# A change to a kernel

A Trainium2 kernel in raw Bass. Each change is traced through the code before it is run; then its result is given, and at the end why.

## The inputs

From the reference program:

~~~python
D_MODEL = 1024
BATCH = 1
SEQ = 256
DEPTH = 1
HEAD_DIM = 64
D_MIX = D_MODEL
MOBA_HEADS = 8
MOBA_BLOCK = 256
MOBA_TOPK = 3
DIFF_HEADS = 4
DIFF_V_DIM = 2 * HEAD_DIM
Q_BLOCK = 128
MOBA_W = MOBA_HEADS * HEAD_DIM
DIFF_QK_W = DIFF_HEADS * 2 * HEAD_DIM
DIFF_V_W = DIFF_HEADS * DIFF_V_DIM
PROJ_COLS = 3 * MOBA_W + 2 * DIFF_QK_W + DIFF_V_W
SPLITS = (MOBA_W, 2 * MOBA_W, 3 * MOBA_W, 3 * MOBA_W + DIFF_QK_W, 3 * MOBA_W + 2 * DIFF_QK_W)
PEER_HEADS = 8
PEER_N_KEYS = 128
PEER_N_EXPERTS = PEER_N_KEYS * PEER_N_KEYS
PEER_D_QUERY = 256
PEER_D_HALF = PEER_D_QUERY // 2
PEER_TOPK = 16
PEER_CHUNK = 128
RMS_EPS = 1e-6
kernel_name = 'hybrid_moba_diffattn_peer_layer'
_drawn_inputs = setup_inputs
def setup_inputs(seed: int = 0) -> dict:
    key = jax.random.key(seed)
    ks = jax.random.split(key, 13)
    f32 = jnp.float32
    def nrm(k, shape, scale):
        return jax.random.normal(k, shape, f32) * scale
    def gain(k, shape):
        return 1.0 + 0.02 * jax.random.normal(k, shape, f32)
    return {
        'x': nrm(ks[0], (BATCH, SEQ, D_MODEL), 1.0),
        'norm1_g': gain(ks[1], (DEPTH, D_MODEL)),
        'w_in': nrm(ks[2], (DEPTH, D_MODEL, PROJ_COLS), D_MODEL ** -0.5),
        'moba_qk_norm_g': gain(ks[3], (DEPTH, 2, HEAD_DIM)),
        'diff_qk_norm_g': gain(ks[4], (DEPTH, 2, HEAD_DIM)),
        'diff_lambda': nrm(ks[5], (DEPTH, 4, HEAD_DIM), 0.1),
        'diff_subln_g': gain(ks[6], (DEPTH, DIFF_V_DIM)),
        'w_out': nrm(ks[7], (DEPTH, D_MIX, D_MODEL), D_MIX ** -0.5),
        'norm2_g': gain(ks[8], (DEPTH, D_MODEL)),
        'peer_w_query': nrm(ks[9], (DEPTH, D_MODEL, PEER_HEADS * PEER_D_QUERY), D_MODEL ** -0.5),
        'peer_sub_keys': nrm(ks[10], (DEPTH, PEER_HEADS, 2, PEER_N_KEYS, PEER_D_HALF), PEER_D_HALF ** -0.5),
        'peer_u': nrm(ks[11], (DEPTH, PEER_N_EXPERTS, D_MODEL), D_MODEL ** -0.5),
        'peer_v': nrm(ks[12], (DEPTH, PEER_N_EXPERTS, D_MODEL), 0.3),
    }
def setup_inputs(seed=0):
    import zlib
    import numpy as np
    out = dict(_drawn_inputs(seed))
    spreads = {}
    factors = {'moba_qk_norm_g': 5.768, 'diff_qk_norm_g': 3.136, 'diff_subln_g': 3.366, 'norm2_g': 3.195}
    for name, (base, spread) in spreads.items():
        noise = np.random.default_rng([zlib.crc32(name.encode()), seed]).standard_normal(out[name].shape)
        drawn = base * np.exp(spread * noise) if base else spread * noise
        out[name] = __import__('jax').numpy.asarray(drawn.astype(out[name].dtype))
    for name, factor in factors.items():
        out[name] = (out[name] * factor).astype(out[name].dtype)
    return out
~~~

## The kernel

This version passes the check below. Parts that the changes do not touch are left out, as marked.

~~~python
import math
from contextlib import ExitStack
import concourse.bass as bass
from concourse import mybir
F32 = mybir.dt.float32
F32R = mybir.dt.float32r
U32 = mybir.dt.uint32
BF16 = mybir.dt.bfloat16
ALU = mybir.AluOpType
ACT = mybir.ActivationFunctionType
AX = mybir.AxisListType
P = 128
SEQ = 256
D = 1024
HALVES = SEQ // P
KD = D // P
HEAD = 64
MOBA_HEADS = 8
DIFF_HEADS = 4
COLS = 512
TOPK = 16
PEER_HEADS = 8
N_KEYS = 128
HP = PEER_HEADS * 2
EPS = 1e-6
LAM_INIT = 0.8 - 0.6 * math.exp(-0.3 * 0)
MASKED = -1.0e30
REMOVED = -3.0e38
W_LOADS = 4
W_PARTS = 3
CHUNK = 4 * COLS
PROJ_CHUNKS = 12
SBUF_END = 229344
CAND_ROWS = 17
BLOCK_ORDER = [3, 4, 0, 1, 5, 2]
QK_TURN = {0: 0, 1: 1, 2: 2, 3: 3}
QK_TENSOR = [2, 3, 0, 1]
INSTANCES = MOBA_HEADS + 2 * DIFF_HEADS
U_RING = 10
V_RING = 11
V_START = 13
WIDER = 104
WQ_ALONE = 4
DIAG_FIRST = 8
DIAG_EARLY = 12
GROUP = 4
LAG = 8
ADDED_ROWS = (246, 248, 250, 252, 254)
UNITS = HALVES * PEER_HEADS
GATHERS = UNITS * TOPK
LATE = 10 * TOPK
LOOP_END = 15 * TOPK
GROUPS = GATHERS // GROUP
UNIT_GROUPS = TOPK // GROUP
EIGHT = TOPK // 2
PROBS = 9
PROBS_BANK = [2, 2, 3, 5, 5, 0, 1, 0, 1]
MIXES_READY = {0: 1, 3: 2, 4: 3}
MIX_AFTER = {0: 0, 4: 1, 6: 4}
MIXES_LAST = max(MIXES_READY)
D_VALUES = [1, 5]
M_VALUES = [3, 9]
M_EXPS = [4, 12]
SK_BANK = [5, 7, 7, 5]
G1, GQK, GSUB = 0, 8, 12
N_GAINS = 13
LATE_GAINS = N_GAINS - KD
def layer(nc, x, norm1_g, w_in, moba_g, diff_g, diff_lambda, subln_g, w_out, norm2_g, w_query, sub_keys,
          peer_u, peer_v, out):
    keep = ExitStack()
    base = (nc.sbuf_base + 31) // 32 * 32
    class Region:
        def __init__(self, at, end=None):
            self.at = at
            self.end = end
        def put(self, name, shape, dt=F32):
            t = nc.alloc_sbuf_tensor_at(name, shape, dt, offset=self.at)
            size = 2 if dt == BF16 else 4
            for n in shape[1:]:
                size *= n
            self.at += (size + 31) // 32 * 32
            assert self.end is None or self.at <= self.end
            return t
    whole = Region(base)
    ident = whole.put("ident", [P, P])
    gains = whole.put("gains", [P, N_GAINS])
    g2_row = whole.put("g2_row", [P, D])
    rows_at = whole.at
    g1_rows = whole.put("g1_rows", [KD, P])
    gain_rows = whole.put("gain_rows", [LATE_GAINS, P])
    lam_in = whole.put("lam_in", [P, 4 * HEAD])
    lam_prod = whole.put("lam_prod", [P, 2, HEAD])
    rows_end = whole.at
    tiny = {}
    qk_sums_at = whole.at
    for name in ("qk_ss", "qk_ms", "qk_sd", "qk_rs"):
        tiny[name] = whole.put("t_" + name, [P, 64])
    qk_sums_end = whole.at
    for name, n in (("ssq", 2), ("ms", 2), ("sd", 2), ("rstd", 2), ("dots", 2), ("edots", 2), ("lam", 2),
                    ("nmax", 32), ("sums", 32),
                    ("rsum", 32), ("rlam", 8), ("d_ss", 8), ("d_ms", 8), ("d_sd", 8), ("d_rs", 8),
                    ("ssq2", 4), ("ms2", 2), ("sd2", 2), ("rstd2", 2), ("ssq2s", 2), ("unused", 2)):
        tiny[name] = whole.put("t_" + name, [P, n])
    qT = whole.put("qT", [P, 2, P])
    iota16 = whole.put("iota16", [P, TOPK, TOPK], BF16)
    key_val = whole.put("key_val", [P, 2, 2, TOPK])
    key_idx = whole.put("key_idx", [P, 2, 2, TOPK], U32)
    cand = whole.put("cand", [P, CAND_ROWS * 8])
    best = whole.put("best", [P, 2, TOPK])
    pos = whole.put("pos", [P, 2, TOPK], U32)
    key_idb = whole.put("key_idb", [P, 2, TOPK], BF16)
    pos_u = whole.put("pos_u", [P, 2, TOPK], U32)
    pos_b = whole.put("pos_b", [P, 3, TOPK], BF16)
    match = whole.put("match", [P, 2, TOPK, TOPK], BF16)
    pair_idx = whole.put("pair_idx", [P, 2, TOPK])
    expert = whole.put("expert", [P, UNITS, TOPK], U32)
    gexp = whole.put("gexp", [P, UNITS, TOPK])
    gsum = whole.put("gsum", [P, 2, UNITS])
    gate = whole.put("gate", [P, 2, TOPK])
    h_dot = whole.put("h_dot", [P, 4, TOPK])
    h_gelu = whole.put("h_gelu", [P, 4, TOPK])
    act_w = whole.put("act_w", [P, 4, TOPK])
    def block_of(size):
        at = whole.at
        whole.at += size
        assert whole.at <= SBUF_END
        return at
    K = 1024
    xn_at = block_of(16 * K)
    wh_at = block_of(24 * K)
    wl_at = block_of(24 * K)
    wr_at = block_of(32 * K)
    qk_at = block_of(4 * K)
    sq_at = block_of(4 * K)
    skt_at = block_of(8 * K)
    scaled_at = block_of(8 * K)
    bias_at = block_of(8 * K)
    v_at = block_of(8 * K)
    x_at = block_of(8 * K)
    qt_at = block_of(8 * K)
    kt_at = block_of(8 * K)
    normed_at = block_of(4 * K)
    e_at = block_of(8 * K)
    mixed_at = block_of(2 * K)
    probs_at = block_of(4 * K)
    skn_at = block_of(8 * K)
    over = Region(xn_at)
    xn_hi = over.put("xn_hi", [P, KD, SEQ], F32R)
    xn_lo = over.put("xn_lo", [P, KD, SEQ], F32R)
    w_hi = Region(wh_at).put("w_hi", [P, W_PARTS, 4, COLS], F32R)
    w_lo = Region(wl_at).put("w_lo", [P, W_PARTS, 4, COLS], F32R)
    w_raw = Region(wr_at).put("w_raw", [P, W_LOADS, CHUNK])
    qk_raw = Region(qk_at).put("qk_raw", [P, HALVES, COLS])
    squares = Region(sq_at).put("squares", [P, 2, COLS])
    skT = Region(skt_at).put("skT", [P, HP, N_KEYS])
    scaled = Region(scaled_at).put("scaled", [P, HALVES, D])
    bias_t = Region(bias_at).put("bias_t", [P, MOBA_HEADS, SEQ])
    v_sb = Region(v_at).put("v_sb", [P, 2, HALVES, COLS])
    x_sb = Region(x_at).put("x_sb", [P, HALVES, D])
    over = Region(qt_at)
    qt = [over.put(f"qt{h}", [P, 2, 4, P]) for h in range(HALVES)]
    kt = Region(kt_at).put("kt", [P, 2, 4, SEQ])
    normed = Region(normed_at).put("normed", [P, 2, COLS])
    soft = Region(e_at).put("soft", [P, 4, COLS])
    mixed = Region(mixed_at).put("mixed", [P, COLS])
    probsT = Region(probs_at).put("probsT", [P, 2, COLS])
    sk_nat = Region(skn_at).put("sk_nat", [P, HP, P])
    mixT = [Region(skt_at + 4 * K).put("mixT0", [P, KD, P]), Region(xn_at).put("mixT1", [P, KD, P])]
    featT = [Region(normed_at).put("featT0", [P, KD, P]), Region(xn_at + 4 * K).put("featT1", [P, KD, P])]
    scores0 = Region(qk_at).put("scores0", [P, 4, 2, N_KEYS])
    scores1 = Region(bias_at).put("scores1", [P, PEER_HEADS, 2, N_KEYS])
    diag_sq = Region(sq_at, sq_at + 4 * K).put("diag_sq", [P, DIAG_FIRST, P])
    diag_mixed = Region(mixed_at, mixed_at + 2 * K).put("diag_mixed", [P, DIAG_EARLY - DIAG_FIRST, P])
    wq_at = {0: wh_at, 1: wl_at, **{4 + i: wr_at + 8 * K * i for i in range(4)}}
    wq = {i: [(0, Region(at).put(f"wq{i}", [P, KD, 2 * P]))] for i, at in wq_at.items() if i <= WQ_ALONE}
    wq_rest = Region(wq_at[WQ_ALONE + 1], wr_at + 32 * K).put("wq_rest", [P, KD, (PEER_HEADS - 1 - WQ_ALONE) * 2 * P])
    wq[2] = [(0, Region(x_at, x_at + 4 * K).put("wq2_low", [P, KD // 2, 2 * P])),
             (KD // 2, Region(qt_at, qt_at + 4 * K).put("wq2_high", [P, KD // 2, 2 * P]))]
    wq[3] = [(0, Region(rows_at, rows_end).put("wq3_rows", [P, 2, 2 * P])),
             (2, Region(qk_sums_at, qk_sums_end).put("wq3_sums", [P, 1, 2 * P])),
             (3, whole.put("wq3_free", [P, KD - 3, 2 * P]))]
    assert whole.at <= SBUF_END
    def wq_block(i, k, c):
        if i > WQ_ALONE:
            at = (i - 1 - WQ_ALONE) * 2 * P + c * P
            return wq_rest[:, k, at:at + P]
        first, part = [piece for piece in wq[i] if piece[0] <= k][-1]
        return part[:, k - first, c * P:(c + 1) * P]
# ... lines 189 to 191 left out
    def u_row(n):
        return u_first[n] if n < len(u_first) else u_rows[n % U_RING]
# ... lines 194 to 204 left out
    def v_row(n):
        return v_rows[v_place[n]]
    def v_before(n):
        return max((m for m in range(n) if v_place[m] == v_place[n]), default=-1)
# ... lines 209 to 215 left out
    def diag_before(m):
        first = freed if diag_turn[m] >= DIAG_EARLY else -1
        return max((i for i in range(m) if diag_turn[i] == diag_turn[m]), default=first)
# ... lines 219 to 221 left out
    with keep:
        xg = keep.enter_context(nc.psum_tensor("xg", [P, 2, COLS], F32))
        xg_row = xg[:, :, :].rearrange("p c n -> p (c n)")
        in_xg = {6: xg[:, 0, :], 4: xg[:, 1, :]}
        ps = [in_xg[i] if i in in_xg else keep.enter_context(nc.psum_tensor(f"bank{i}", [P, COLS], F32)) for i in range(8)]
        def sem(name):
            return keep.enter_context(nc.semaphore(name))
# ... lines 229 to 295 left out
        featT_done = sem("featT_done")
        featT_ready = [sem("featT_ready_low"), sem("featT_ready_high")]
# ... lines 298 to 303 left out
        scores_ready = sem("scores_ready")
# ... lines 305 to 315 left out
        def x2_bank(h, c):
            return 6 + h - 2 * c
        def y_bank(h, c):
            return x2_bank(h, c) if h else c
        def query_event(e):
            return divmod(e, HP)
        def multiplied(n):
            return n - sum(r < n for r in ADDED_ROWS)
        def v_here(eng, n):
            eng.wait_ge(v_landed[v_place[n]], 16 * v_turn[n])
        def need(eng, s, value):
            if not isinstance(value, int) or value > 0:
                eng.wait_ge(s, value)
        def w_source(j):
            if j >= PROJ_CHUNKS:
                kh, c = divmod(j - PROJ_CHUNKS, 2)
                m, kh = w_out, 1 - kh
            else:
                w, kh = divmod(j, 2)
                m, c = w_in, BLOCK_ORDER[w]
            return m[0, kh * COLS:(kh + 1) * COLS, c * COLS:(c + 1) * COLS].rearrange("(k p) n -> p k n", p=P)
        def instance(n):
            if n < MOBA_HEADS:
                return 0, n // 2, HEAD * (n % 2)
            i, j = divmod(n - MOBA_HEADS, 2)
            return 1, i, HEAD * j
        def batch(b):
            h, at = (0, b) if b < 4 else (1, b - 4)
            wide = 4 // (h + 1)
            pair, r = divmod(at, 2)
            diff = pair < DIFF_HEADS // wide
            first = MOBA_HEADS + 2 * wide * pair + r if diff else 2 * (wide * pair - DIFF_HEADS) + r
            return h, wide, diff, first
        def batch_bank(b):
            return b % 2 + (2 if b < 4 else 0)
        def soft_cols(b):
            h, wide, _, _ = batch(b)
            return [slice(t * (h + 1) * P, (t + 1) * (h + 1) * P) for t in range(wide)]
        def normalise(eng, q):
            eng.tensor_tensor(normed[:, q % 2, :].rearrange("p (h d) -> p h d", d=HEAD),
                              qk_raw[:, q % 2, :].rearrange("p (h d) -> p h d", d=HEAD),
                              tiny["qk_rs"][:, 8 * q:8 * q + 8].unsqueeze(2).to_broadcast([P, 8, HEAD]), ALU.mult)\
               .then_inc(normed_ready, 1)
        def group_bank(w, h):
            return h + 2 if w == 0 else h
# ... lines 361 to 386 left out
            def query_weights(i):
                for first, part in wq[i]:
                    n = part.shape[1]
                    sp.dma_start(part[:, :, :], w_query[0, first * P:(first + n) * P, i * 256:(i + 1) * 256]
                                 .rearrange("(k p) n -> p k n", p=P)).then_inc(wq_loaded[i], 16)
# ... lines 392 to 412 left out
        def _(pool):
# ... lines 414 to 435 left out
            def gather_u(n):
                u, s = divmod(n, TOPK)
                need(pool, u_used, n - U_RING + 1)
                pool.indirect_dma_start(u_row(n)[:, :], None, peer_u[0],
                                        bass.IndirectOffsetOnAxis(ap=expert[:, u, s:s + 1], axis=0))\
                    .then_inc(u_landed[n % U_RING], 16)
            def gather_v(n):
# ... lines 443 to 450 left out
                pool.indirect_dma_start(v_row(n)[:, :], None, peer_v[0],
                                        bass.IndirectOffsetOnAxis(ap=expert[:, u, s:s + 1], axis=0))\
                    .then_inc(v_landed[v_place[n]], 16)
            for g in range(GROUPS + LAG // GROUP):
                if g < GROUPS:
                    if g == 0:
# ... lines 457 to 461 left out
                    for n in range(g * GROUP, (g + 1) * GROUP):
# ... lines 463 to 466 left out
                        gather_u(n)
                if g * GROUP >= LAG:
                    for n in range(g * GROUP - LAG, (g + 1) * GROUP - LAG):
                        if n == 0:
                            pool.wait_ge(skT_done, 4)
# ... lines 472 to 481 left out
        def _(act):
# ... lines 483 to 485 left out
            def w_upper_first(part):
                act.wait_ge((w_first_loaded, w_loaded[0])[part], 16)
                act.activation(w_hi[:, 0, 2 * part:2 * part + 2, :].rearrange("p k n -> p (k n)"),
                               w_raw[:, 0, part * 2 * COLS:(part + 1) * 2 * COLS], ACT.Copy)\
                   .then_inc((w_hi_first, w_hi_done)[part], 1)
            def xn_upper(pair):
                act.wait_ge(xnT_done, pair + 1)
                for i in range(2):
                    k = 2 * pair + i
                    ins = act.activation(xn_hi[:, k, :], ps[4 + pair][:, i * SEQ:(i + 1) * SEQ], ACT.Copy,
                                         scale=gains[:, G1 + k:G1 + k + 1])
                ins.then_inc(xn_hi_done, 1)
            def w_upper(j):
                act.wait_ge(w_loaded[j % W_LOADS], 16 * (j // W_LOADS + 1))
                need(act, w_used, j - W_PARTS + 1)
                act.activation(w_hi[:, j % W_PARTS, :, :].rearrange("p k n -> p (k n)"), w_raw[:, j % W_LOADS, :], ACT.Copy)\
                   .then_inc(w_hi_done, 1)
# ... lines 503 to 531 left out
            def qkT_evac(q):
                b, h = QK_TENSOR[q // 2], q % 2
                act.wait_ge(qkT_done, q + 1)
                to = qt[h][:, b // 2, :, :] if b % 2 == 0 else kt[:, b // 2, :, h * P:(h + 1) * P]
                act.activation(to, ps[4 + h][:, :].rearrange("p (b t) -> p b t", b=4), ACT.Copy,
                               scale=gains[:, GQK + b:GQK + b + 1]).then_inc(qkT_ready, 1)
            def skT_evac(j):
                act.wait_ge(skT_done, j + 1)
                act.activation(skT[:, 4 * j:4 * j + 4, :], ps[SK_BANK[j]][:, :].rearrange("p (a n) -> p a n", a=4), ACT.Copy)\
                   .then_inc(skT_ready, 1)
            def exponentials(b):
                h, wide, diff, first = batch(b)
                act.wait_ge(nmax_ready, b + 1)
                for t, cols in enumerate(soft_cols(b)):
                    c = h * INSTANCES + first + 2 * t
                    ins = act.activation(soft[:, b % 4, cols], soft[:, b % 4, cols], ACT.Exp, scale=-1.0,
                                         bias=tiny["nmax"][:, c:c + 1], accum_out=tiny["sums"][:, c:c + 1])
                ins.then_inc(exp_done, 1)
            def probs_evac(s):
                act.wait_ge(probsT_done, s + 1)
                need(act, values_done, s - 1)
                act.activation(probsT[:, s % 2, :], ps[PROBS_BANK[s]][:, :], ACT.Copy).then_inc(probsT_ready, 1)
            def d_squares(h):
                act.wait_ge(values_done, D_VALUES[h])
                if h:
                    act.wait_ge(u_used, len(u_first))
                act.activation(scaled[:, h, 0:COLS], ps[7][:, :], ACT.Square).then_inc(d_sq_done, 1)
            def d_deviation(h):
                act.wait_ge(d_ms_ready, h + 1)
                act.activation(tiny["d_sd"][:, 4 * h:4 * h + 4], tiny["d_ms"][:, 4 * h:4 * h + 4], ACT.Sqrt).then_inc(d_sd_ready, 1)
            def mixT_evac(h, kh):
                act.wait_ge(mixT_done, 2 * h + 2 - kh)
                act.activation(mixT[h][:, 4 * kh:4 * kh + 4, :].rearrange("p k t -> p (k t)"), ps[5 + 2 * kh][:, :], ACT.Copy,
                               scale=gains[:, GSUB:GSUB + 1] if kh else 1.0).then_inc(mixT_ready, 1)
            for j in range(PROJ_CHUNKS):
                w = j // 2
                turn = QK_TURN.get(w - 1) if j % 2 == 0 else None
                if j == 9:
                    probs_evac(0)
                if j == 2:
                    late_gains()
                    act.wait_ge(rstd_ready, 1)
                if j % 2 == 0 and w:
                    group_copy(w - 1, 0)
                    group_copy(w - 1, 1)
                if j + 2 < PROJ_CHUNKS:
                    w_upper(j + 2)
                if j == 0:
                    for h in range(HALVES):
                        act.activation(scaled[:, h, :], x_sb[:, h, :], ACT.Square, accum_out=tiny["ssq"][:, h:h + 1])\
                           .then_inc(ssq_done, 1)
                if j == 1:
                    act.wait_ge(ms_ready, 1)
                    act.activation(tiny["sd"][:, :], tiny["ms"][:, :], ACT.Sqrt).then_inc(sd_ready, 1)
                if j == 4:
                    qkT_evac(0)
                    qkT_evac(1)
                if turn is not None:
                    need(act, qk_ms_ready, turn)
                    act.wait_ge(copied, 2 * w)
                    act.activation(squares[:, :, :].rearrange("p a b -> p (a b)"), qk_raw[:, :, :].rearrange("p a b -> p (a b)"),
                                   ACT.Square).then_inc(sq_done, 1)
                    cols = slice(16 * turn, 16 * turn + 16)
                    act.wait_ge(qk_ms_ready, turn + 1)
                    act.activation(tiny["qk_sd"][:, cols], tiny["qk_ms"][:, cols], ACT.Sqrt).then_inc(qk_sd_ready, 1)
                if j == 5:
                    qkT_evac(2)
                    qkT_evac(3)
                if j == 7:
                    act.wait_ge(dots_ready, 2)
                    act.activation(tiny["edots"][:, :], tiny["dots"][:, :], ACT.Exp).then_inc(edots_ready, 1)
                    exponentials(0)
                    exponentials(1)
                    qkT_evac(4)
                    qkT_evac(5)
                if j == 9:
                    qkT_evac(6)
                    qkT_evac(7)
                if j == 10:
                    exponentials(2)
                    exponentials(3)
            d_squares(0)
            d_deviation(0)
            group_copy(5, 0)
            probs_evac(1)
            probs_evac(2)
            mixT_evac(0, 1)
            mixT_evac(0, 0)
            exponentials(4)
            exponentials(5)
            def x2_squares(h, c):
                act.wait_ge(x2_done if h else x2_scaled, 2 * h + c + 1)
                unread = scaled[:, 1, c * COLS:(c + 1) * COLS] if h else squares[:, c, :]
                act.activation(unread, ps[x2_bank(h, c)][:, :], ACT.Square,
                               accum_out=tiny["ssq2"][:, 2 * h + c:2 * h + c + 1]).then_inc(ssq_done, 1)
            def x2_deviation(h):
                act.wait_ge(ms_ready, h + 2)
                act.activation(tiny["sd2"][:, h:h + 1], tiny["ms2"][:, h:h + 1], ACT.Sqrt).then_inc(sd_ready, 1)
            def feat_evac(h, quad):
                act.wait_ge(featT_done, 2 * h + quad + 1)
                act.activation(featT[h][:, 4 * quad:4 * quad + 4, :].rearrange("p k t -> p (k t)"), ps[2 + quad][:, :],
                               ACT.Copy).then_inc(featT_ready[0], 1)
            def scores_evac(e):
                h, hp = query_event(e)
                act.wait_ge(scores_done, e + 1)
                act.wait_ge(rstd2_ready, h + 1)
                i, a = divmod(hp, 2)
                if h == 0:
                    need(act, expert_ready, i - 3)
                to = (scores0[:, i % 4, a, :], scores1[:, i, a, :])[h]
                act.activation(to, ps[2 + e % 2][:, 0:P], ACT.Copy, scale=tiny["rstd2"][:, h:h + 1]).then_inc(scores_ready, 1)
            def query_evac(e):
                act.wait_ge(query_done, e + 1)
                if e >= 2:
                    act.wait_ge(scores_done, e - 1)
                act.activation(qT[:, e % 2, :], ps[2 + e % 2][:, 0:P], ACT.Copy).then_inc(query_ready, 1)
            x2_squares(0, 0)
            feat_evac(0, 0)
            skT_evac(0)
            x2_squares(0, 1)
            x2_deviation(0)
            query_evac(0)
            scores_evac(0)
            query_evac(1)
            scores_evac(1)
            act.wait_ge(featT_done, 2)
            for c in range(2):
                act.activation(scaled[:, 0, c * COLS:(c + 1) * COLS], ps[x2_bank(0, c)][:, :], ACT.Copy).then_inc(x2_kept, 1)
            act.wait_ge(late_v_done, 1)
            act.activation(v_sb[:, 0, 1, :], ps[5][:, :], ACT.Copy, scale=tiny["rstd"][:, 1:2]).then_inc(copied, 1)
            skT_evac(1)
            exponentials(6)
            exponentials(7)
            query_evac(2)
            query_evac(3)
            scores_evac(2)
            scores_evac(3)
            probs_evac(3)
            skT_evac(2)
            skT_evac(3)
            probs_evac(4)
            exponentials(8)
            exponentials(9)
            probs_evac(5)
            probs_evac(6)
            def gate_exp(u):
                act.wait_ge(gexp_in, u + 1)
                act.activation(gexp[:, u, :], gexp[:, u, :], ACT.Exp).then_inc(gexp_done, 1)
            def gelu(g):
                u, s = divmod(g * GROUP, TOPK)
                act.wait_ge(u_used, (g + 1) * GROUP)
                act.activation(h_gelu[:, u % 4, s:s + GROUP], h_dot[:, u % 4, s:s + GROUP], ACT.Gelu).then_inc(gelu_done, 1)
            def diagonal(n):
                u, s = divmod(n, TOPK)
                m = multiplied(n)
                need(act, v_used, diag_before(m) + 1)
                act.activation(diag_all[diag_turn[m]], ident[:, :], ACT.Copy, scale=act_w[:, u % 4, s:s + 1])\
                   .then_inc(diag_ready, 1)
            gate_exp(0)
            d_squares(1)
            exponentials(10)
            exponentials(11)
            probs_evac(7)
            probs_evac(8)
            act.wait_ge(probsT_done, MIXES_LAST + 1)
            d_deviation(1)
            for g in range(GROUPS + 1):
                if g < GROUPS:
                    gelu(g)
                if g == 11:
                    x2_deviation(1)
                if g:
                    act.wait_ge(act_ready, g)
                    for n in range((g - 1) * GROUP, g * GROUP):
                        if n not in ADDED_ROWS:
                            diagonal(n)
                        if n == 9:
                            mixT_evac(1, 1)
                            mixT_evac(1, 0)
                        if n == 25:
                            x2_squares(1, 0)
                            x2_squares(1, 1)
                        if n == 56:
                            feat_evac(1, 0)
                            feat_evac(1, 1)
                        u, at = divmod(n - 2, TOPK)
                        if u == 0:
                            if at == 4:
                                query_evac(4)
                            if at == 6:
                                query_evac(5)
                            if at == 7:
                                scores_evac(4)
                            if at == 9:
                                scores_evac(5)
                        if 0 <= u <= 4:
                            e = 2 * (u + 3)
                            if at == 10:
                                query_evac(e)
                            if at == 12:
                                query_evac(e + 1)
                            if at == 13:
                                scores_evac(e)
                            if at == 15:
                                scores_evac(e + 1)
                        u, at = divmod(n, TOPK)
                        if 5 <= u <= 8:
                            e = HP + 4 * (u - 5) + at // 4
                            if at % 4 == 1:
                                query_evac(e)
                            if at % 4 == 3:
                                scores_evac(e)
                        if n == GATHERS // 2 + DIAG_FIRST:
                            for c in range(2):
                                act.activation(y_rows[0][:, c * COLS:(c + 1) * COLS], ps[y_bank(0, c)][:, :], ACT.Copy)\
                                   .then_inc(y_ready[0], 1)
                if g % UNIT_GROUPS == 2 and 1 <= (g + 2) // UNIT_GROUPS < UNITS:
                    gate_exp((g + 2) // UNIT_GROUPS)
        @block.vector
        def _(dve):
            steps = [0]
            def mark(ins):
                steps[0] += 1
                ins.then_inc(dve_step, 1)
                return steps[0]
            def link(ins):
                dve.wait_ge(dve_step, mark(ins))
            def w_rest(j):
                dve.wait_ge(w_hi_done, j + 1)
                dve.tensor_tensor(w_lo[:, j % W_PARTS, :, :].rearrange("p k n -> p (k n)"), w_raw[:, j % W_LOADS, :],
                                  w_hi[:, j % W_PARTS, :, :].rearrange("p k n -> p (k n)").bitcast(F32), ALU.subtract)\
                   .then_inc(w_lo_done, 1)
            def w_rest_first(part):
                dve.wait_ge((w_hi_first, w_hi_done)[part], 1)
                dve.tensor_tensor(w_lo[:, 0, 2 * part:2 * part + 2, :].rearrange("p k n -> p (k n)"),
                                  w_raw[:, 0, part * 2 * COLS:(part + 1) * 2 * COLS],
                                  w_hi[:, 0, 2 * part:2 * part + 2, :].rearrange("p k n -> p (k n)").bitcast(F32), ALU.subtract)\
                   .then_inc((w_lo_first, w_lo_done)[part], 1)
            def xn_rest(pair):
                dve.wait_ge(xn_hi_done, pair + 1)
                for i in range(2):
                    k = 2 * pair + i
                    src, hi = ps[4 + pair][:, i * SEQ:(i + 1) * SEQ], xn_hi[:, k, :].bitcast(F32)
                    ins = dve.scalar_tensor_tensor(xn_lo[:, k, :], src, gains[:, G1 + k:G1 + k + 1], hi, ALU.mult, ALU.subtract)
                ins.then_inc(xn_lo_done, 1)
            w_rest_first(0)
            xn_rest(0)
            w_rest_first(1)
            for pair in range(1, 4):
                xn_rest(pair)
            w_rest(1)
            def lam_dots():
                dve.wait_ge(lam_loaded, 16)
                for i in range(2):
                    dve.tensor_tensor_reduce(out=lam_prod[:, i, :], in0=lam_in[:, 2 * i * HEAD:(2 * i + 1) * HEAD],
                                             in1=lam_in[:, (2 * i + 1) * HEAD:(2 * i + 2) * HEAD], scale=1.0, scalar=0.0,
                                             op0=ALU.mult, op1=ALU.add, accum_out=tiny["dots"][:, i:i + 1])\
                       .then_inc(dots_ready, 1)
            def bias_and_max(b):
                h, wide, diff, first = batch(b)
                dve.wait_ge(logits_done, b + 1)
                head = first - MOBA_HEADS - b % 2 + 1 if diff else first
                for t, cols in enumerate(soft_cols(b)):
                    c = h * INSTANCES + first + 2 * t
                    ins = dve.tensor_tensor_reduce(out=soft[:, b % 4, cols], in0=ps[batch_bank(b)][:, cols],
                                                   in1=bias_t[:, head + 2 * t, P - h * P:SEQ], scale=-1.0, scalar=-REMOVED,
                                                   op0=ALU.add, op1=ALU.min, accum_out=tiny["nmax"][:, c:c + 1])
                ins.then_inc(nmax_ready, 1)
            def mix_diff(b):
                h, wide, diff, first = batch(b)
                c = h * INSTANCES + first
                dve.wait_ge(exp_done, b + 2)
                need(dve, probsT_done, MIX_AFTER[b])
                link(dve.reciprocal(tiny["rsum"][:, c:c + 2 * wide], tiny["sums"][:, c:c + 2 * wide]))
                r = 4 * h + (first - MOBA_HEADS) // 2
                link(dve.tensor_scalar(tiny["rlam"][:, r:r + wide], tiny["rsum"][:, c + 1:c + 2 * wide:2], tiny["lam"][:, 1:2],
                                       None, ALU.mult))
                cols = soft_cols(b)
                for t in range(wide):
                    second = soft[:, (b + 1) % 4, cols[t]]
                    at = mark(dve.tensor_scalar(second, second, tiny["rlam"][:, r + t:r + t + 1], None, ALU.mult))
                dve.wait_ge(dve_step, at)
                for t in range(wide):
                    ins = dve.scalar_tensor_tensor(mixed[:, cols[t]], soft[:, b % 4, cols[t]],
                                                   tiny["rsum"][:, c + 2 * t:c + 2 * t + 1], soft[:, (b + 1) % 4, cols[t]],
                                                   ALU.mult, ALU.subtract)
                ins.then_inc(mixed_ready, 1)
            def d_mean(h):
                dve.wait_ge(d_sq_done, h + 1)
                link(dve.tensor_reduce(tiny["d_ss"][:, 4 * h:4 * h + 4], scaled[:, h, 0:COLS].rearrange("p (h d) -> p h d", d=P),
                                       AX.X, ALU.add))
                dve.tensor_scalar(tiny["d_ms"][:, 4 * h:4 * h + 4], tiny["d_ss"][:, 4 * h:4 * h + 4], 1.0 / P, EPS,
                                  ALU.mult, ALU.add).then_inc(d_ms_ready, 1)
            def d_scale(h):
                dve.wait_ge(d_sd_ready, h + 1)
                link(dve.reciprocal(tiny["d_rs"][:, 4 * h:4 * h + 4], tiny["d_sd"][:, 4 * h:4 * h + 4]))
                dve.tensor_tensor(scaled[:, h, COLS:D].rearrange("p (h d) -> p h d", d=P),
                                  ps[7][:, :].rearrange("p (h d) -> p h d", d=P),
                                  tiny["d_rs"][:, 4 * h:4 * h + 4].unsqueeze(2).to_broadcast([P, DIFF_HEADS, P]),
                                  ALU.mult).then_inc(mix_ready, 1)
            def moba_scale(h):
                c = h * INSTANCES
                dve.wait_ge(exp_done, M_EXPS[h])
                link(dve.reciprocal(tiny["rsum"][:, c:c + MOBA_HEADS], tiny["sums"][:, c:c + MOBA_HEADS]))
                dve.wait_ge(values_done, M_VALUES[h])
                dve.tensor_tensor(scaled[:, h, 0:COLS].rearrange("p (h d) -> p h d", d=HEAD),
                                  ps[5][:, :].rearrange("p (h d) -> p h d", d=HEAD),
                                  tiny["rsum"][:, c:c + MOBA_HEADS].unsqueeze(2).to_broadcast([P, MOBA_HEADS, HEAD]),
                                  ALU.mult).then_inc(mix_ready, 1)
            for j in range(PROJ_CHUNKS):
                w = j // 2
                turn = QK_TURN.get(w - 1) if j % 2 == 0 else None
                if j == 6:
                    dve.wait_ge(bias_ready, 1)
                    bias_and_max(0)
                    bias_and_max(1)
                if turn is not None:
                    cols = slice(16 * turn, 16 * turn + 16)
                    dve.wait_ge(sq_done, turn + 1)
                    link(dve.tensor_reduce(tiny["qk_ss"][:, cols], squares[:, :, :].rearrange("p a (h d) -> p (a h) d", d=HEAD),
                                           AX.X, ALU.add))
                    dve.tensor_scalar(tiny["qk_ms"][:, cols], tiny["qk_ss"][:, cols], 1.0 / HEAD, EPS, ALU.mult, ALU.add)\
                       .then_inc(qk_ms_ready, 1)
                if j + 2 < PROJ_CHUNKS:
                    w_rest(j + 2)
                if j == 0:
                    dve.wait_ge(ssq_done, 2)
                    dve.tensor_scalar(tiny["ms"][:, :], tiny["ssq"][:, :], 1.0 / D, EPS, ALU.mult, ALU.add).then_inc(ms_ready, 1)
                if j == 1:
                    dve.wait_ge(sd_ready, 1)
                    dve.reciprocal(tiny["rstd"][:, :], tiny["sd"][:, :]).then_inc(rstd_ready, 1)
                    lam_dots()
                if turn is not None:
                    dve.wait_ge(qk_sd_ready, turn + 1)
                    ins = dve.reciprocal(tiny["qk_rs"][:, cols], tiny["qk_sd"][:, cols])
                    if turn < 2:
                        link(ins)
                        for q in (2 * turn, 2 * turn + 1):
                            need(dve, qkT_done, q - 1)
# ... lines 871 to 890 left out
            def x2_mean(h):
                dve.wait_ge(ssq_done, 2 + 2 * h + 2)
                link(dve.tensor_tensor(tiny["ssq2s"][:, h:h + 1], tiny["ssq2"][:, 2 * h:2 * h + 1],
                                       tiny["ssq2"][:, 2 * h + 1:2 * h + 2], ALU.add))
                dve.tensor_scalar(tiny["ms2"][:, h:h + 1], tiny["ssq2s"][:, h:h + 1], 1.0 / D, EPS, ALU.mult, ALU.add)\
                   .then_inc(ms_ready, 1)
            def x2_rstd(h):
                dve.wait_ge(sd_ready, h + 2)
                dve.reciprocal(tiny["rstd2"][:, h:h + 1], tiny["sd2"][:, h:h + 1]).then_inc(rstd2_ready, 1)
            def x2_gain(h, c):
                dve.wait_ge(x2_done, 2 * h + c + 1)
                if h:
                    dve.wait_ge(ssq_done, 2 + 2 * h + c + 1)
                cols = slice(c * COLS, (c + 1) * COLS)
                dve.tensor_tensor(scaled[:, h, cols], ps[x2_bank(h, c)][:, :], g2_row[:, cols], ALU.mult).then_inc(x2_scaled, 1)
# ... lines 906 to 1003 left out
            def dots(first, count):
                for n in range(first, first + count):
                    u, s = divmod(n, TOPK)
                    row = u_row(n)
                    dve.wait_ge(u_landed[n % U_RING], 16 * (n // U_RING + 1))
                    dve.tensor_tensor_reduce(out=row[:, :], in0=row[:, :], in1=xg_row, scale=1.0, scalar=0.0,
                                             op0=ALU.mult, op1=ALU.add, accum_out=h_dot[:, u % 4, s:s + 1])\
                       .then_inc(u_used, 1)
# ... lines 1012 to 1095 left out
        def _(pe):
# ... lines 1097 to 1107 left out
            def chunk_products(j, h, bank):
                kh = j % 2
                for k in range(4):
                    for n, (a, b) in enumerate(((xn_hi, w_hi), (xn_hi, w_lo), (xn_lo, w_hi))):
                        ins = mm(ps[bank][:, :], a[:, 4 * kh + k, h * P:(h + 1) * P], b[:, j % W_PARTS, k, :],
                                 start=kh == 0 and k == 0 and n == 0, stop=kh == 1 and k == 3 and n == 2)
                return ins
            def qk_transposes(q):
                pe.wait_ge(normed_ready, q + 1)
                for b in range(4):
                    ins = pe.transpose(ps[4 + q % 2][:, b * P:(b + 1) * P], normed[:, q % 2, b * P:(b + 1) * P], ident[:, :])
                ins.then_inc(qkT_done, 1)
            def key_transposes(j):
                for i in range(4):
                    ins = pe.transpose(ps[SK_BANK[j]][:, i * P:(i + 1) * P], sk_nat[:, 4 * j + i, :], ident[:, :])
                ins.then_inc(skT_done, 1)
            def logits(b):
                h, wide, diff, first = batch(b)
                for t, cols in enumerate(soft_cols(b)):
                    kind, blk, r = instance(first + 2 * t)
                    rows = slice(r, r + HEAD)
                    ins = mm(ps[batch_bank(b)][:, cols], qt[h][rows, kind, blk, :], kt[rows, kind, blk, 0:(h + 1) * P],
                             start=True, stop=True)
                ins.then_inc(logits_done, 1)
            def mixed_transposes(s):
                pe.wait_ge(mixed_ready, MIXES_READY[s])
                for t in range(4):
                    ins = pe.transpose(ps[PROBS_BANK[s]][:, t * P:(t + 1) * P], mixed[:, t * P:(t + 1) * P], ident[:, :])
                ins.then_inc(probsT_done, 1)
            def soft_transposes(s, b):
                pe.wait_ge(exp_done, b + 1)
                for t in range(4):
                    ins = pe.transpose(ps[PROBS_BANK[s]][:, t * P:(t + 1) * P], soft[:, b % 4, t * P:(t + 1) * P], ident[:, :])
                ins.then_inc(probsT_done, 1)
# ... lines 1142 to 1197 left out
                if j == 8:
                    mixed_transposes(0)
                if j == 9:
                    pe.wait_ge(probsT_ready, 1)
                    pe.wait_ge(qkT_ready, 8)
                    logits(2)
                    logits(3)
                if j == 10:
                    pe.wait_ge(copied, 9)
                    values(0, 0)
            pe.wait_ge(nmax_ready, 4)
            soft_transposes(1, 2)
            soft_transposes(2, 3)
            def x_into(c):
                mm(ps[x2_bank(1, c)][:, :], ident[:, :], x_sb[:, 1, c * COLS:(c + 1) * COLS], start=True, stop=False)
            def mix_transposes(h, kh):
                pe.wait_ge(mix_ready, 2 * h + 2 - kh)
                for k in range(4 * kh, 4 * kh + 4):
                    ins = pe.transpose(ps[5 + 2 * kh][:, (k % 4) * P:(k % 4 + 1) * P], scaled[:, h, k * P:(k + 1) * P], ident[:, :])
                ins.then_inc(mixT_done, 1)
            def out_product(h, c, kh, k):
                j = PROJ_CHUNKS + 2 * (1 - kh) + c
                if h == 0 and k == 0:
                    pe.wait_ge(w_loaded[j % W_LOADS], 16 * (j // W_LOADS + 1))
                if k == 0 and c == 0:
                    pe.wait_ge(mixT_ready, 2 * h + 2 - kh)
                last = kh == 0 and k == 3
                if h == 0 and kh == 0 and k == 0:
                    pe.wait_ge(x_added, c + 1)
                ins = mm(ps[x2_bank(h, c)][:, :], mixT[h][:, 4 * kh + k, :], w_raw[:, j % W_LOADS, k * COLS:(k + 1) * COLS],
                         start=h == 0 and kh == 1 and k == 0, stop=last or (h == 0 and k == 3), skip_group_check=h == 0)
                if last:
                    ins.then_inc(x2_done, 1)
                elif h == 0 and k == 3:
                    ins.then_inc(out_half_done, 1)
                elif (h, c, kh, k) == (1, 0, 1, 3):
                    ins.then_inc(w_out_used, 1)
            mix_transposes(0, 1)
            pe.wait_ge(copied, 11)
            pe.wait_ge(qkT_ready, 8)
            logits(4)
            logits(5)
            values(1, 2)
            values(2, 3)
            for k in range(4):
                out_product(0, 0, 1, k)
            mix_transposes(0, 0)
            for k in range(4):
                out_product(0, 1, 1, k)
            for c in range(2):
                for k in range(4):
                    out_product(0, c, 0, k)
            def x2_transposes(h, quad):
                pe.wait_ge(x2_scaled, 2 * h + quad + 1)
                for k in range(4 * quad, 4 * quad + 4):
                    ins = pe.transpose(ps[2 + quad][:, (k % 4) * P:(k % 4 + 1) * P], scaled[:, h, k * P:(k + 1) * P],
                                       ident[:, :])
                ins.then_inc(featT_done, 1)
            def key_scores(e):
                h, hp = query_event(e)
                pe.wait_ge(query_ready, e + 1)
                mm(ps[2 + e % 2][:, 0:P], qT[:, e % 2, :], skT[:, hp, :], start=True, stop=True).then_inc(scores_done, 1)
            def query(e):
                h, hp = query_event(e)
                i, c = divmod(hp, 2)
                if c == 0 and i <= WQ_ALONE:
                    pe.wait_ge(wq_loaded[i], 16 * len(wq[i]))
                elif c == 0:
                    pe.wait_ge(wq_rest_loaded, 16)
                if e >= 2:
                    pe.wait_ge(scores_ready, e - 1)
                for k in range(KD):
                    if e == 0 and k % 4 == 0:
                        pe.wait_ge(featT_ready[k // 4], 1)
                    if e == 1 and k == 5:
                        key_scores(0)
                    ins = mm(ps[2 + e % 2][:, 0:P], wq_block(i, k, c), featT[h][:, k, :],
                             start=k == 0, stop=k == KD - 1)
                ins.then_inc(query_done, 1)
            def head_queries(i):
                query(2 * i)
                query(2 * i + 1)
                if i:
                    key_scores(2 * i)
                key_scores(2 * i + 1)
            x2_transposes(0, 0)
            pe.wait_ge(sk_loaded, 16)
            key_transposes(0)
            x2_transposes(0, 1)
            head_queries(0)
            pe.wait_ge(skT_ready, 1)
            chunk_products(PROJ_CHUNKS - 2, 1, 5)
            chunk_products(PROJ_CHUNKS - 1, 1, 5).then_inc(late_v_done, 1)
            pe.wait_ge(nmax_ready, 5)
            logits(6)
            pe.wait_ge(nmax_ready, 6)
            logits(7)
            key_transposes(1)
            head_queries(1)
            pe.wait_ge(copied, 12)
            mixed_transposes(3)
            pe.wait_ge(skT_ready, 2)
            key_transposes(2)
            pe.wait_ge(nmax_ready, 7)
            logits(8)
            pe.wait_ge(nmax_ready, 8)
            logits(9)
            pe.wait_ge(skT_ready, 3)
            values(3, 4)
            key_transposes(3)
            pe.wait_ge(skT_ready, 4)
            mixed_transposes(4)
            values(4, 6)
            pe.wait_ge(probsT_ready, 5)
            pe.wait_ge(nmax_ready, 9)
            soft_transposes(5, 8)
            pe.wait_ge(nmax_ready, 10)
            soft_transposes(6, 9)
            pe.wait_ge(probsT_ready, 6)
            logits(10)
            pe.wait_ge(probsT_ready, 7)
            logits(11)
            values(5, 8)
            values(6, 9)
            pe.wait_ge(nmax_ready, 11)
            soft_transposes(7, 10)
            pe.wait_ge(nmax_ready, 12)
            soft_transposes(8, 11)
            values(7, 10)
            values(8, 11)
            pe.wait_ge(x2_kept, 2)
            pe.wait_ge(probsT_ready, PROBS)
            for c in range(2):
                mm(ps[y_bank(0, c)][:, :], ident[:, :], scaled[:, 0, c * COLS:(c + 1) * COLS], start=True, stop=True)\
                    .then_inc(x2_moved, 1)
            def out_step(step):
                if step == 0:
                    x_into(0)
                elif step < 5:
                    out_product(1, 0, 1, step - 1)
                elif step == 5:
                    pe.wait_ge(mixT_ready, 4)
                    x_into(1)
                elif step < 10:
                    out_product(1, 1, 1, step - 6)
                else:
                    out_product(1, (step - 10) // 4, 0, (step - 10) % 4)
            def row_product(n):
                m = multiplied(n)
                h = n // (GATHERS // 2)
                for c in range(2 if n < GATHERS - 1 else 1):
                    ins = mm(ps[y_bank(h, c)][:, :], diag_all[diag_turn[m]],
                             v_row(n)[:, c * COLS:(c + 1) * COLS],
                             start=False, stop=True, skip_group_check=True)
                ins.then_inc(v_used, 1)
            for n in range(LATE):
                u, at = divmod(n, TOPK)
                pe.wait_ge(diag_ready, n + 1)
                v_here(pe, n)
                row_product(n)
                if n == 8:
                    mix_transposes(1, 1)
                    mix_transposes(1, 0)
                if n == 11:
                    pe.wait_ge(mixT_ready, 3)
                if 11 <= n <= 15:
                    out_step(n - 11)
                if 16 <= n <= 22:
                    for step in range(2 * n - 27, min(2 * n - 25, 18)):
                        out_step(step)
                if n == 52:
                    pe.wait_ge(scores_ready, 12)
                    x2_transposes(1, 0)
                    x2_transposes(1, 1)
                if n == 57:
                    pe.wait_ge(featT_ready[0], 3)
                if n == 4:
                    query(4)
                if n == 6:
                    query(5)
                if n == 7:
                    key_scores(4)
                if n == 9:
                    key_scores(5)
                if u <= 4:
                    e = 2 * (u + 3)
                    if at == 10:
                        query(e)
                    if at == 12:
                        query(e + 1)
                    if at == 13:
                        key_scores(e)
                    if at == 15:
                        key_scores(e + 1)
                if 5 <= u <= 8:
                    e = HP + 4 * (u - 5) + at // 4
                    if at % 4 == 0:
                        query(e)
                    if at % 4 == 2:
                        key_scores(e)
            with pe.Fori(0, LOOP_END - LATE, TOPK) as done:
                for n in range(LATE, LATE + TOPK):
                    pe.wait_ge(diag_ready, done + (n + 1))
                    pe.wait_ge(v_landed[v_place[n]], done + 16 * v_turn[n])
                    row_product(n)
            for n in range(LOOP_END, GATHERS):
                if n not in ADDED_ROWS:
                    pe.wait_ge(diag_ready, multiplied(n) + 1)
                    v_here(pe, n)
                    row_product(n)
_INS = ['x', 'norm1_g', 'w_in', 'moba_qk_norm_g', 'diff_qk_norm_g', 'diff_lambda', 'diff_subln_g', 'w_out', 'norm2_g',
        'peer_w_query', 'peer_sub_keys', 'peer_u', 'peer_v']
def kernel(**inputs):
    import numpy as _np
    import concourse.bacc as _bacc
    from concourse import mybir as _mybir
    from concourse.bass_utils import run_bass_kernel_spmd as _run
    nc = _bacc.Bacc("TRN2", target_bir_lowering=False, num_devices=1)
    arrays, args = {}, []
    for name in _INS:
        a = _np.ascontiguousarray(inputs[name])
        arrays[f"in_{name}_dram"] = a
        args.append(nc.dram_tensor(f"in_{name}_dram", a.shape, _mybir.dt.from_np(a.dtype), kind="ExternalInput").ap())
    args.append(nc.dram_tensor("out_0_dram", (1, SEQ, D), _mybir.dt.float32, kind="ExternalOutput").ap())
    layer(nc, *args)
    r = _run(nc, [arrays], core_ids=[0])
    return r.results[0]["out_0_dram"]
~~~

## The check

Each version is built for the chip and then run in the instruction-level simulator with its race detector on. The run must end, and the outputs must be finite and agree with the reference within bounds. A version can fail by a data race, a semaphore race, a deadlock, NaN or inf, wrong values, a read of memory that it has not written, or a refusal by the build. The simulator fills memory that was never written with NaN and refuses most reads of bytes that still belong to an earlier tile. The race detector takes semaphore waits and drains, with what follows from them, as order. Queue order serves between TensorE's matmuls and transposes, except in the row-tile case below; on another engine it does not order a compute instruction's write after an earlier compute instruction's read, whatever the distance. It also counts as data races, when nothing orders them, two engines on one PSUM bank and 32-partition quadrant, reads included; two matmuls from different row tiles of one tiling mode into one bank and quadrant; and two Pool instructions in which different Q7 cores both read or both write the same 16 partitions, the cores being counted from each operand's start partition. A wait on an engine's compute instruction covers its earlier compute instructions. Most reads of SBUF or PSUM bytes last written under another tensor's name are refused, padding included.

## Change 1, to the kernel above

~~~diff
--- before.py
+++ after.py
@@ -44,7 +44,7 @@
 DIAG_FIRST = 8
 DIAG_EARLY = 12
 GROUP = 4
-LAG = 8
+LAG = 12
 ADDED_ROWS = (246, 248, 250, 252, 254)
 UNITS = HALVES * PEER_HEADS
 GATHERS = UNITS * TOPK
@@ -695,6 +695,10 @@
             probs_evac(8)
             act.wait_ge(probsT_done, MIXES_LAST + 1)
             d_deviation(1)
+            query_evac(4)
+            query_evac(5)
+            scores_evac(4)
+            scores_evac(5)
             for g in range(GROUPS + 1):
                 if g < GROUPS:
                     gelu(g)
@@ -715,24 +719,15 @@
                             feat_evac(1, 0)
                             feat_evac(1, 1)
                         u, at = divmod(n - 2, TOPK)
-                        if u == 0:
-                            if at == 4:
-                                query_evac(4)
-                            if at == 6:
-                                query_evac(5)
-                            if at == 7:
-                                scores_evac(4)
-                            if at == 9:
-                                scores_evac(5)
                         if 0 <= u <= 4:
                             e = 2 * (u + 3)
-                            if at == 10:
+                            if at == 6:
                                 query_evac(e)
-                            if at == 12:
+                            if at == 8:
                                 query_evac(e + 1)
-                            if at == 13:
+                            if at == 9:
                                 scores_evac(e)
-                            if at == 15:
+                            if at == 11:
                                 scores_evac(e + 1)
                         u, at = divmod(n, TOPK)
                         if 5 <= u <= 8:
@@ -1330,6 +1325,7 @@
             for c in range(2):
                 mm(ps[y_bank(0, c)][:, :], ident[:, :], scaled[:, 0, c * COLS:(c + 1) * COLS], start=True, stop=True)\
                     .then_inc(x2_moved, 1)
+            head_queries(2)
             def out_step(step):
                 if step == 0:
                     x_into(0)
@@ -1371,23 +1367,15 @@
                     x2_transposes(1, 1)
                 if n == 57:
                     pe.wait_ge(featT_ready[0], 3)
-                if n == 4:
-                    query(4)
-                if n == 6:
-                    query(5)
-                if n == 7:
-                    key_scores(4)
-                if n == 9:
-                    key_scores(5)
                 if u <= 4:
                     e = 2 * (u + 3)
-                    if at == 10:
+                    if at == 6:
                         query(e)
-                    if at == 12:
+                    if at == 8:
                         query(e + 1)
-                    if at == 13:
+                    if at == 9:
                         key_scores(e)
-                    if at == 15:
+                    if at == 11:
                         key_scores(e + 1)
                 if 5 <= u <= 8:
                     e = HP + 4 * (u - 5) + at // 4
~~~

### Trace

1. The hunks, in order.
 - `LAG` 8 to 12: the Pool loop becomes `range(64 + 3)`, and `gather_v` trails `gather_u` by 12 rows.
 - ACT, before the group loop: `query_evac(4)`, `query_evac(5)`, `scores_evac(4)`, `scores_evac(5)`. They touch `qT` slots 0 and 1, banks 2 and 3, `scores0[:, 2]`.
 - ACT, in the loop: the `u == 0` block for events 4 and 5 goes; events 6 to 15 move from at 10/12/13/15 to 6/8/9/11, with `at` from `n - 2`.
 - PE, before the rows: `head_queries(2)`.
 - PE, in the rows: events 4 and 5 go from n = 4, 6, 7, 9; events 6 to 15 move four rows earlier.

2. `LAG`. The last Pool trip is g = 66, which gathers V rows 252 to 255, so all 256 rows are covered. V row 0 is now gathered at g = 3, after `gather_u(15)`, which needs `u_used` >= 15 - 10 + 1 = 6. At LAG 8 the requirement was g = 2, row 11, `u_used` >= 2. For V row 4g - 12 the requirement is `u_used` >= 4g - 6, six rows ahead. So a score that DVE needs must be made four rows earlier to keep the old slack, and the diff moves events 6 to 15 by exactly four. Could Pool block at a unit's start? On entering unit 3, V rows through 48 - 13 = 35 are issued, and unit 3's last `key_scores(7)` is at n = 11. That circle stays open. The route calls on DVE and the body of `gather_v` are left out, so their waits are not judged.

3. Events 4 and 5. PE: `head_queries(2)` issues `query(4)`, `query(5)`, `key_scores(4)`, `key_scores(5)`. `query(4)` waits `scores_ready` >= 3 and `query(5)` >= 4; ACT runs `scores_evac(0)` to `(3)` before the probability evacuations, so both are met. ACT issues its four evacuations in the order of PE's products. `query_evac(4)` waits `query_done` 5; `key_scores(4)` waits `query_ready` 5. `query_evac(5)` waits `scores_done` 4, already reached. `scores_evac(4)` has `need(act, expert_ready, -1)`, which emits nothing. Is bank 2 or 3 still holding something? `PROBS_BANK` last uses them at s = 2; batches from 4 use banks 0 and 1. `key_scores(3)` was evacuated before `query(5)` by the `scores_ready` wait. The `wq_loaded[2]` wait remains inside `query`. No fault appears here.

4. Events 6 and 7, the first moved trip. PE: n = 6 `query(6)` (waits `scores_ready` 5), n = 8 `query(7)`, n = 9 `key_scores(6)`, n = 11 `key_scores(7)`. ACT: n = 8 `query_evac(6)`, n = 10 `query_evac(7)`, n = 11 `scores_evac(6)`, n = 13 `scores_evac(7)`. `key_scores(6)` at PE row 9 waits `query_ready` 7, given in ACT's iteration 8. `key_scores(7)` at row 11 waits for ACT's iteration 10. ACT diagonals in between wait only on older `v_used` values as far as printed, so no circle is seen. At n = 8 `mix_transposes(1, ...)` uses banks 7 and 5, distinct from 2 and 3.

5. Middle trip, u = 2: `query(10)` at n = 38, `key_scores(11)` at n = 43, `scores_evac(11)` in ACT's n = 45. At n = 52 PE has `pe.wait_ge(scores_ready, 12)`, which counts events 0 to 11. It is met, and `x2_transposes(1, 0)` and `(1, 1)` then write all 512 columns of `ps[2]` and `ps[3]`.

6. Trip u = 3, e = 12. Those transposes have to stay in banks 2 and 3 until ACT copies them out: `feat_evac(h, quad)` reads `ps[2 + quad][:, :]`, and ACT calls it at n == 56. PE's guard is `if n == 57: pe.wait_ge(featT_ready[0], 3)`. Before, `query(12)` stood at at == 10, n = 58, behind that guard. Now at == 6 gives n = 54, and `query(13)` at at == 8 gives n = 56. Both precede the n = 57 wait.

7. Does another wait hold `query(12)` back? Its waits are `wq_rest_loaded` 16 (i = 6 is above `WQ_ALONE`) and `scores_ready` >= 11, already satisfied by the 12 at n = 52. `featT_ready` is waited on inside `query` only for e == 0. The row's own waits are `diag_ready` >= 55 and `v_here(pe, 54)`. ACT's `diagonal(54)` gives `diag_ready` 55, while `feat_evac(1, 0)` follows `diagonal(56)` on ACT. So no increment that PE has waited for comes after the reads. `v_landed` comes from a gather; `gather_v(54)` cannot wait for PE past row 54, and no printed line ties it to ACT's `feat_evac`.

8. The other direction: `feat_evac(1, 0)` waits `featT_done` >= 3, and `(1, 1)` >= 4, both given at n = 52. Neither mentions `query_done` 13. So PE's eight matmuls of `query(12)` into `ps[2][:, 0:P]`, `start=True`, and ACT's read of `ps[2][:, :]`, same bank and all four quadrants, are unordered. The same holds for `query(13)` on `ps[3]` against `feat_evac(1, 1)`. The Trainium skill, in its PSUM page, says a TensorE write and a ScalarE read of one bank and quadrant at once is a collision, which the hardware does not arbitrate.

9. Could this become a hang first? PE reaches the n = 57 wait after `query(13)`; `query(13)` needs `scores_ready` >= 12 only. ACT passes `diagonal(56)`, runs both `feat_evac` calls, and `featT_ready[0]` reaches 3. Then `query_evac(12)` follows, with `query_done` 13 given. No circle. If `query(12)` does land first, `featT[1]` takes query values in place of transposes in its first 128 columns per bank, so values would be wrong too, but only downstream.

10. The rest. u = 4: `query(14)` at n = 70, `key_scores(15)` at n = 75, ACT's last at n = 77; `query(16)` at n = 80 waits `scores_ready` 15. Events 16 to 31 are unmoved, and `key_scores(17)` at n = 86 needs `u_used` of about 92; where DVE waits for it is left out.

11. Weighing: the conflict on banks 2 and 3 at rows 54 to 56 follows from printed waits on every schedule, as the two accesses have no order either way. Wrong values are a consequence seen later, and a deadlock through hidden DVE waits is only possible. The forecast is a data race, `query(12)` on PE against `feat_evac(1, 0)` on ACT.

Verdict before the run: it fails with a data race (chance of passing: 3 in 100).

### Result

The version failed with a data race.

~~~text
PsumBankConflict: PSUM bank conflict (core 0): PE WRITE(bank2) and the earlier Activation READ(bank2) both use PSUM bank 4, partitions 0-31, and nothing orders them: the earlier instruction is Activation instruction #224 and engine PE is only synchronized with Activation instructions through #219.
Prior Instruction I-2797 : ACT Activation wait:S[featT_done]>=3 out=[dt.float32@featT1_123_set:[[1024, 128], [1, 512]]] in=[dt.float32@bank2_set:[[512, 128], [1, 512]], 0, 1, 0] func=ActivationFunctionType.Copy  update:S[featT_ready_low]++1
Current Instruction I-6264 :  PE Matmult wait:S[scores_ready]>=11 out=[dt.float32@bank2_set:[[512, 128], [1, 128]]] in=[dt.float32@featT0_122_set:[[1024, 128], [1, 128]], dt.float32@wq_rest_131_set+256:[[6144, 128], [1, 128]]] start_tensor_calc=True stop_tensor_calc=False tile_size=(128, 128) tile_position=(0, 0) 
~~~

## Trying a fix

Steps 6 to 8 found this. I-2797 is `feat_evac(1, 0)`, waiting `featT_done` >= 3; I-6264 is the first matmul of `query(12)`, waiting `scores_ready` >= 11. PE is synchronized through Activation #219, short of #224. The `featT_ready[0]` wait must precede `query(12)` at n = 54.

~~~diff
--- before.py
+++ after.py
@@ -1366,5 +1366,5 @@
                     x2_transposes(1, 0)
                     x2_transposes(1, 1)
-                if n == 57:
+                if n == 54:
                     pe.wait_ge(featT_ready[0], 3)
                 if u <= 4:
~~~

Count 3 covers both h = 1 evacuations, so it orders banks 2 and 3 before `query(12)` and `query(13)`. The new risk is a circle: PE stops after row 54 until ACT passes `diagonal(56)`. ACT then needs `u_used` 64 and `act_ready` 15, whose gathers end at V row 47, and diagonal slots from likely much older rows. Event 12 was not needed there before either. Later left-out waits remain the main doubt. Chance of passing: 85 in 100.

The patched version passed the check.

The pass confirms that the wait for `featT_ready[0]` >= 3, now at n == 54 ahead of `query(12)`, closes the race without a deadlock in the simulator; the patched version was not run on a chip. It cures the fault and keeps the whole change. PE gives up running rows 55 and 56 before the two copies are done. Moving transposes, copies and guard all four rows earlier might also mend it; it rests on DVE lines that are left out.

## Why change 1 failed

The deciding rule is the one in the Trainium skill's PSUM page: two engines on one bank and quadrant need an order. Before the change `query(12)` stood at n = 58, behind two things in row 57 that gave it: the guard on `featT_ready[0]`, and `diag_ready` 58, since `diagonal(57)` follows the copies on ACT.

A chip could be harmed: the two accesses could collide, or PE could overwrite the transposes before they are copied (not run).

The trace in hindsight. The forecast was right. Steps 6 and 7 decided it, with the pair that the message names.

Step 3 is false in "ACT runs `scores_evac(0)` to `(3)` before the probability evacuations": `probs_evac(0)`, `(1)` and `(2)` come earlier; `probs_evac(3)` and later ones follow. The bank conclusion stands.

Steps 2, 7 and 10 lean on left-out DVE or `gather_v` lines. The patched version keeps `LAG` 12 and the moved queries, so the deadlock doubts of steps 2 and 10 are settled for the simulator. Step 8's second pair, `query(13)` on `ps[3]`, is likely the same race; in the patched version the wait for count 3 orders it too.

To carry over. When PE products are moved to earlier rows of an unrolled loop, check that each still follows the wait that frees its PSUM bank, such as a guard pinned to a fixed row that stayed behind.
